# A change to a kernel

A Trainium2 kernel in raw Bass. Each change is traced through the code before it is run; then its result is given, and at the end why.

## The inputs

From the reference program:

~~~python
D_MODEL = 1024
BATCH = 1
SEQ = 512
DEPTH = 1
GDN_HEADS = 8
GDN_HEAD_DIM = 128
GDN_WIDTH = GDN_HEADS * GDN_HEAD_DIM
GDN_CHUNK = 64
CONV_K = 5
DIL_GROUPS = ((128, 1), (512, 4), (2048, 16))
DIL_N_GROUPS = 3
DIL_HEADS_PER_GROUP = 4
DIL_HEADS = DIL_N_GROUPS * DIL_HEADS_PER_GROUP
DIL_HEAD_DIM = 128
DIL_WIDTH = DIL_HEADS * DIL_HEAD_DIM
DIL_OUT_WIDTH = DIL_HEADS_PER_GROUP * DIL_HEAD_DIM
DIL_BLOCK = 64
REL_BUCKETS = 32
REL_MAX_DIST = 1024
D_FF = 4 * D_MODEL
EPS = 1e-6
NEG = -1e30
C_QA = 0
C_KA = C_QA + GDN_WIDTH
C_VA = C_KA + GDN_WIDTH
C_ZA = C_VA + GDN_WIDTH
C_AF = C_ZA + GDN_WIDTH
C_AB = C_AF + GDN_HEADS
C_BF = C_AB + GDN_HEADS
C_BB = C_BF + GDN_HEADS
C_QB = C_BB + GDN_HEADS
C_KB = C_QB + DIL_WIDTH
C_VB = C_KB + DIL_WIDTH
C_GA = C_VB + DIL_WIDTH
C_GB = C_GA + D_MODEL
IN_COLS = C_GB + D_MODEL
DEPTH_2 = 2
GRID_W = 64
ROPE_THETA = 10000.0
HEAD_DIM = 64
BLOCK = 128
WINDOW = 128
A_HEADS = 6
A_KV_HEADS = 2
B_HEADS = 6
B_KV_HEADS = 2
C_HEADS = 4
def setup_inputs(seed=0):
    out = dict(first_inputs(seed))
    for name, value in second_inputs(seed + 1).items():
        if name != "x":
            out[name + "_2"] = value
    return out
def setup_inputs(seed=0):
    import zlib
    import numpy as np
    out = dict(_drawn_inputs(seed))
    spreads = {}
    factors = {'norm_g_2': 8.0,
     'a_q_norm_2': 8.0,
     'a_k_norm_2': 8.0,
     'b_sink_2': 8.0,
     'c_q_norm_2': 8.0,
     'c_kv_norm_2': 8.0,
     'final_g_2': 2.668}
    for name, (base, spread) in spreads.items():
        noise = np.random.default_rng([zlib.crc32(name.encode()), seed]).standard_normal(out[name].shape)
        drawn = base * np.exp(spread * noise) if base else spread * noise
        out[name] = __import__('jax').numpy.asarray(drawn.astype(out[name].dtype))
    for name, factor in factors.items():
        out[name] = (out[name] * factor).astype(out[name].dtype)
    return out
~~~

## The kernel

This version passes the check below. Parts that the changes do not touch are left out, as marked.

~~~python
from contextlib import ExitStack
import math
import numpy as np
import concourse.bass as bass
from concourse import mybir
F32 = mybir.dt.float32
F32R = mybir.dt.float32r
ALU = mybir.AluOpType
ACT = mybir.ActivationFunctionType
AX = mybir.AxisListType.X
P = 128
S = 512
TT = S // P
D = 1024
KO = D // P
FF = 4 * D
EPS = 1e-6
# ... lines 18 to 22 left out
LAYERS = 2
RAW_SLOTS = 4
SPLIT_SLOTS = 3
SLOT = KO * 256
BANKS = 8
# ... lines 28 to 41 left out
    for half in range(2):
        out += [(f"GA{half}", KO, 512), (f"WA{half}", KO, 512), (f"GB{half}", KO, 512), (f"WB{half}", 4, 512)]
    out += [(f"WO{i}", KO, 512) for i in range(2)]
    for hf in range(2):
# ... lines 46 to 77 left out
    for at, rel, ok in ((0, o1, np.abs(o1) <= 64), (1024, o2 * 4, np.abs(o2) <= 64),
                        (1280, o2 * 4, (o2 % 4 == 0) & (np.abs(o2) <= 4 * 64))):
# ... lines 80 to 98 left out
    row, col = i[:, None], i[None, :]
    ident = np.eye(P, dtype=np.float32)
# ... lines 101 to 105 left out
        low = ((row // b) % 2 == 1) & (col // b == row // b - 1)
# ... lines 107 to 110 left out
    tabs = []
# ... lines 112 to 131 left out
def build(nc, xT, cols, base, gdnc, tabs, wgate, relb, sel, small, wts, out, scratch, old):
    subs = sub_list()
    offs = np.concatenate([[0], np.cumsum([P * k * n for _, _, k, n in subs])])
    table, banks, frees = {}, {}, {}
    known, old_banks, old_frees = old if old else ({}, {}, {})
    ctx = ExitStack()
    with ctx:
        def sb(name, shape):
            return ctx.enter_context(nc.sbuf_tensor(name, shape, F32))
        def sem(name):
            return ctx.enter_context(nc.semaphore(name))
        psum = [ctx.enter_context(nc.psum_tensor(f"bank{i}", [P, 512], F32)) for i in range(BANKS)]
# ... lines 144 to 149 stand in the diff
            def stage(self, s, barrier=True):
                i = STAGES.index(s)
                if i and self.who != "pool":
                    table[("end", STAGES[i - 1], self.who)] = (sems[STAGES[i - 1], self.who], self.n)
                self.sem, self.n = sems[s, self.who], 0
                for w in ("pe", "act", "dve"):
                    if i and barrier:
                        self.wait_ge(*at(("end", STAGES[i - 1], w)))
                if s == "zgate" and barrier:
                    self.wait_ge(*at(("end", "gdn", "pool")))
            def last(self):
                return self.sem, self.n
            def wait_ge(self, s, v):
                if v > self.seen.get(s.name, 0):
                    self.seen[s.name] = v
                    self.eng.wait_ge(s, v)
            def did(self, *labels, free=None):
                self.n += 1
                for l in labels:
                    assert l not in table, l
                    table[l] = (self.sem, self.n)
                if free:
                    frees.setdefault(free, []).append((self.sem, self.n))
                return self.sem, 1
        def at(label):
            if not known:
                return psum_sem, 0
            s, v = known[label]
            return byname[s], v
        byname = {s.name: s for s in sems.values()}
        psum_sem = sems["load", "pe"]
        XH = [ctx.enter_context(nc.sbuf_tensor(f"x_part{i}", [P, KO, S], F32R)) for i in range(2)]
# ... lines 182 to 185 left out
        BASE = sb("BASE", [P, 3 * P])
        COL = sb("COL", [P, NCOL])
        ident, ones, bones = (BASE[:, i * P:(i + 1) * P] for i in range(3))
        STAT = sb("STAT", [P, 8 * 64 + 1])
        def wk(at, *shape):
            n = int(np.prod(shape))
            v = WK[:, at:at + n]
            if len(shape) == 2:
                return v.rearrange("p (a b) -> p a b", b=shape[1])
            if len(shape) == 3:
                return v.rearrange("p (a b c) -> p a b c", b=shape[1], c=shape[2])
            return v
        def col(name, i=0, n=1):
            a = COLS[name][0] + i
            return COL[:, a:a + n]
        def parts(name, at, *shape):
            n = int(np.prod(shape))
            out = []
            for i in range(2):
                t = nc.alloc_sbuf_tensor_at(name=f"{name}{i}", shape=[P, *shape], dtype=F32R, offset=wk_base + 4 * (at + i * n))
                out.append(t)
            return out
        XT = wk(8192, KO, S)
# ... lines 209 to 240 left out
        out_done = sem("out_done")
# ... lines 242 to 256 left out
        def weights(chunk, c):
            i = next(i for i, (n, c0, k, m) in enumerate(subs) if n == chunk and c0 <= c < c0 + m)
            _, c0, k, n = subs[i]
            q["pe"].wait_ge(*at(("split", i)))
            return [w.rearrange("p (k n) -> p k n", n=n) for w in (high_part(i), low_part(i))], c - c0, i
        rounded = [0]
        def ahead(chunk=None, c=0, upto=None):
            act = q["act"]
            if upto is None:
                upto = next(i for i, (n, c0, k, m) in enumerate(subs) if n == chunk and c0 <= c < c0 + m) + SPLIT_SLOTS
                if upto < first_after_gdn + SPLIT_SLOTS:
                    upto = min(upto, first_after_gdn - 1)
            while rounded[0] <= min(upto, len(subs) - 1):
                i = rounded[0]
                if i >= SPLIT_SLOTS:
                    act.wait_ge(*at(("subfree", i - SPLIT_SLOTS)))
                act.wait_ge(*at(("w", i)))
                act.eng.activation(high_part(i), raw_part(i), ACT.Copy).then_inc(*act.did(("hi", i)))
                rounded[0] += 1
        def used(i):
            table[("subfree", i)] = q["pe"].last()
        block = ctx.enter_context(nc.Block())
        q = {}
        def job(name, pool=range(BANKS)):
            pe = q["pe"]
            turn = turns.get(tuple(pool), 0)
            turns[tuple(pool)] = turn + 1
            bank = pool[turn % len(pool)]
            for s, v in old_frees.get(tenant.get(bank), []):
                pe.wait_ge(byname[s], v)
            if known and bank in tenant:
                assert tenant[bank] in old_frees, ("never freed", tenant[bank])
            tenant[bank] = name
            banks[name] = bank
            return psum[bank]
        turns, tenant = {}, {}
        def ps(name):
            return psum[old_banks.get(name, 0)]
        def fm(name, chunk, c0, src, bank=None, start=True, stop=True, need=None):
            pe = q["pe"]
            W, c, i = weights(chunk, c0)
            b = bank if bank is not None else job(name)
            kn = len(src[0])
            for k in range(kn):
                if need:
                    pe.wait_ge(*at(need(k)))
                for n, (w, x) in enumerate(((0, 0), (0, 1), (1, 0))):
                    mm = pe.eng.matmul(b[:, :], W[w][:, k, c:c + P], src[x][k], start=start and k == 0 and n == 0,
                                       stop=stop and k == kn - 1 and n == 2)
            mm.then_inc(*pe.did(*([("pe", name)] if stop else [])))
            used(i)
        def tm(bank, lo, chunk, c0, n, src, labels=()):
            pe = q["pe"]
            W, c, i = weights(chunk, c0)
            for k in range(KO):
                for j, (w, x) in enumerate(((0, 0), (1, 0), (0, 1))):
                    mm = pe.eng.matmul(bank[:, lo:lo + n], src[x](k), W[w][:, k, c:c + n], start=k == 0 and j == 0,
                                       stop=k == KO - 1 and j == 2)
            mm.then_inc(*pe.did(*labels))
            used(i)
# ... lines 317 to 327 stand in the diff
            SQ = norm_mem(nm)[0]
            for k in range(n):
# ... lines 330 to 336 stand in the diff
                for done in need(k):
                    act.wait_ge(*done)
# ... lines 339 to 342 left out
            act.eng.activation(STAT[:, 512:513], col("one"), ACT.Ln).then_inc(*act.did())
            act.wait_ge(*at(("pe", nm)))
            act.eng.activation(RSB, ps(nm)[:, :], ACT.Ln, bias=col("eps"), scale=1.0 / D)\
# ... lines 346 to 356 stand in the diff
            def low(k):
# ... lines 358 to 372 stand in the diff
        GC_ = wk(12288, 18 * P)
        QF = wk(14592, HEADS, S)
        KF = wk(18688, HEADS, S)
        VTOK = wk(22784, TT, HEADS, P)
        KTOK = wk(26880, TT, HEADS, P)
        OTOK = wk(30976, TT, HEADS, P)
# ... lines 379 to 386 left out
        WGS = parts("w_gate_part", 19200, KO, 32)
        GF = wk(19712, S)
# ... lines 389 to 407 left out
        def gates_sum_pe():
# ... lines 409 to 412 left out
            for t in range(TT):
# ... lines 414 to 416 left out
                mm = pe.eng.matmul(b[:, 64 + t * 16:64 + t * 16 + 16], ones, Gg[:, t, :], start=True, stop=True)
            mm.then_inc(*pe.did(("pe", "gc")))
        def load_act():
            act = q["act"]
            act.stage("load")
            act.wait_ge(*at("const"))
            def arrived(k):
# ... lines 424 to 430 stand in the diff
            act.eng.activation(EA, col("a_log", 0, 16), ACT.Exp).then_inc(*act.did("ea"))
# ... lines 432 to 535 left out
                    act.eng.activation(RS2[:, i, :], ps(("ss", c, i))[:, :], ACT.Ln, bias=col("eps"))\
# ... lines 537 to 556 left out
                    act.eng.activation(SQ2[:, i, :], dst_tile(c, i), ACT.Square).then_inc(*act.did(("sq", c, i)))
# ... lines 558 to 615 left out
                    .then_inc(*dve.did(("scaled", c, i), *([("ktile", c, i)] if c >= 2 else [])))
        T_, U_, P_, A_, QM_ = range(5)
# ... lines 618 to 903 left out
        QB = wk(26880, 3, S)
        KB = wk(28416, 3, S)
        VB = wk(29952, TT, 3 * P)
        LG = wk(31488, 2, 768)
        PT = wk(33024, 2, 768)
        BI = wk(34560, 2, 768)
        BR = wk(12288, 1536)
        VF = wk(12288, 3, S)
# ... lines 912 to 1103 left out
                V.tensor_scalar(DST[:, n, 1:2], DST[:, n, 0:1], -1.0, None, ALU.mult).then_inc(*dve.did(("nm", n)))
            def scaled(n):
                dve.wait_ge(*at(("pr", n)))
                V.reciprocal(DRI[:, n:n + 1], DST[:, n, 2:3]).then_inc(*dve.did())
                dve.wait_ge(*dve.last())
                V.tensor_scalar(LG[:, n % 2, :], LG[:, n % 2, :], DRI[:, n:n + 1], None, ALU.mult).then_inc(*dve.did(("pn", n)))
# ... lines 1110 to 1162 left out
        def merge_dve():
# ... lines 1164 to 1166 left out
            for half in range(2):
# ... lines 1168 to 1172 left out
                for i in range(4):
# ... lines 1174 to 1177 left out
                    V.tensor_tensor(TM[:, i, :], TM[:, i, :], SG[:, i, :], ALU.add).then_inc(*dve.did(("mg", half, 1, i)))
                for i in range(4):
                    dve.wait_ge(*at(("mgh", half, i)))
# ... lines 1181 to 1230 stand in the diff
                    for i in range(4):
                        fm(("f2", hf, 4 * half + i), f"F2{hf}{half}{kb}", i * P, [[x[:, kb * KO + k, :] for k in range(KO)] for x in FT],
                           bank=bs[i], start=kb == 0, stop=kb == 1, need=lambda k: ("fl", hf, kb * KO + k))
        def ff_act(hf):
            act = q["act"]
            act.stage(f"ff{hf + 1}")
            for j in range(HF):
                act.wait_ge(*at(("relu", hf, j)))
                act.eng.activation(FT[0][:, j, :], RL[:, j % 4, :], ACT.Square).then_inc(*act.did(("fh", hf, j)))
                if j % 2:
# ... lines 1241 to 1248 stand in the diff
            dve.stage(f"ff{hf + 1}")
            def low(j):
                r = RL[:, j % 4, :]
                dve.wait_ge(*at(("fh", hf, j)))
                V.tensor_tensor(r, r, r, ALU.mult).then_inc(*dve.did())
                dve.wait_ge(*dve.last())
# ... lines 1255 to 1261 stand in the diff
            for k in range(KO):
# ... lines 1263 to 1283 stand in the diff
        UQ = SMALL[:, 0:768].rearrange("p (k n) -> p k n", k=2)
        UKV = SMALL[:, 768:1280]
        LST = wk(36864, 256)
        QKF = wk(15360, 8, S)
        CQ = wk(19456, 4, S)
        CK = wk(21504, 4, S)
# ... lines 1290 to 1295 stand in the diff
        LGP = SQL
        SC_A, SC_C = 64 ** -0.5, 96 ** -0.5
        def attention_heads():
# ... lines 1299 to 1305 left out
            for h in range(4):
                out.append((CQ[0:96, h, :], CK[0:96, h, :], 256 + 64 * h, 768 + 64 * h, SC_C, "C", h))
            return [out[i] for i in (12, 6, 0, 7, 1, 8, 2, 13, 9, 3, 10, 4, 14, 11, 5, 15)]
# ... lines 1309 to 1330 stand in the diff
                pe.wait_ge(*at((L, "qn", i)))
                b = job((L, "rot", i))
                E.matmul(b[:, :], tab("ra") if i < 4 else tab("rb"), QKF[:, i, :], start=True, stop=True).then_inc(*pe.did(("pe", (L, "rot", i))))
# ... lines 1334 to 1387 left out
            def av(n, t):
# ... lines 1389 to 1394 left out
                for j, k in enumerate(ks):
                    mm = E.matmul(ob[:, t * 64:(t + 1) * 64], PTB[:, t % 2, j * P:(j + 1) * P], VT2[:, k, vc:vc + 64], start=j == 0, stop=j == len(ks) - 1)
# ... lines 1397 to 1406 left out
            for j in range(KO):
                b = job((L, "mt", j))
                pe.wait_ge(*at((L, "otm")))
                for t in range(TT):
# ... lines 1411 to 1432 stand in the diff
                act.wait_ge(*at(("pe", (L, "ass", i))))
                A.activation(RSL[:, i, :], ps((L, "ass", i))[:, :], ACT.Ln, bias=col("eps"), scale=1.0 / 64).then_inc(*act.did(free=(L, "ass", i)))
# ... lines 1435 to 1455 stand in the diff
                act.wait_ge(*at((L, "anorm")))
                A.activation(RSL[:, i, :], ps((L, "css", i))[:, :], ACT.Ln, bias=col("eps"), scale=1.0 / m).then_inc(*act.did(free=(L, "css", i)))
            act.wait_ge(*act.last())
            for i in range(2):
# ... lines 1460 to 1466 stand in the diff
                A.activation(CQ[0:96, h, :], ps((L, "uq", h))[0:96, :], ACT.Copy).then_inc(*act.did((L, "cqc", h), free=(L, "uq", h)))
# ... lines 1468 to 1470 left out
            for t in range(TT):
                act.wait_ge(*at(("pe", (L, "uv", t))))
                A.activation(VT2[:, t, 256:512], ps((L, "uv", t))[:, 0:256], ACT.Copy).then_inc(*act.did(free=(L, "uv", t)))
            for g in range(2):
# ... lines 1475 to 1481 stand in the diff
            steps = len(heads) * TT
            for i in range(steps + 2):
                if i < steps:
# ... lines 1485 to 1492 left out
                    src = LGB[:, t, 0:w] if kind == "B" else ps((L, "l", n, t))[:, 0:w]
# ... lines 1494 to 1496 left out
                    if t == TT - 1 and kind == "B":
                        A.activation(LST[:, 32 + 4 * (n % 2):36 + 4 * (n % 2)], LST[:, 8 * (n % 2) + 4:8 * (n % 2) + 8], ACT.Exp,
                                     bias=col("sink", 6 * l + h)).then_inc(*act.did((L, "esink", n)))
                if i >= 2 and i % 2 == 0:
# ... lines 1501 to 1510 stand in the diff
                e.wait_ge(*at((L, "av", *((n, t - 2) if t >= 2 else (n - 1, t + 2)))))
            w = P * (4 if heads[n][5] != "B" else 2 if t in (0, 3) else 3)
            dst, src = PTB[:, t % 2, 0:w], ps((L, "pt", n, t))[:, 0:w]
            ins = e.eng.activation(dst, src, ACT.Copy) if e.who == "act" else e.eng.tensor_copy(dst, src)
            ins.then_inc(*e.did((L, "ptc", n, t), free=(L, "pt", n, t)))
        LGB = CL.rearrange("p a b -> p (a b)")[:, 0:12 * P].rearrange("p (a b) -> p a b", b=3 * P)
        def lay_dve(l):
# ... lines 1518 to 1526 stand in the diff
                g = col("aqn" if i < 3 else "akn", l)
# ... lines 1528 to 1533 stand in the diff
                V.tensor_tensor(dst[0:m], dst[0:m], c[0:m], ALU.mult).then_inc(*dve.did())
                dve.wait_ge(*dve.last())
                V.tensor_tensor(dst[0:m], dst[0:m], tmp[0:m], ALU.add).then_inc(*dve.did(*lab))
            for i in range(4):
                dve.wait_ge(*at(("pe", (L, "ass", i))))
# ... lines 1539 to 1544 stand in the diff
                g = col("cqn", 2 * l + i) if i < 2 else col("ckvn", l)
                V.scalar_tensor_tensor(out=CL[0:m, i, :], in0=CL[0:m, i, :], scalar=g[0:m], in1=RSL[0:m, i // 2, :], op0=ALU.mult, op1=ALU.mult)\
# ... lines 1547 to 1576 left out
                V.tensor_reduce(mx, src, AX, ALU.max).then_inc(*dve.did(**({} if kind == "B" else dict(free=(L, "l", n, t)))))
# ... lines 1578 to 1581 left out
                    V.tensor_scalar(nm, mx, -1.0, None, ALU.mult).then_inc(*dve.did((L, "nm", n, t)))
                else:
                    V.tensor_scalar(nm, mx, -sc, None, ALU.mult).then_inc(*dve.did((L, "nm", n, t)))
# ... lines 1585 to 1601 left out
            for i in range(steps + 6):
# ... lines 1603 to 1606 left out
                if i >= 5 and (i - 5) % TT == TT - 1:
# ... lines 1608 to 1620 stand in the diff
            eng.dma_start(COL[:, :], cols).then_inc(const_in, 16)
            for i in range(KO // 2):
                eng.dma_start(XT[:, 2 * i:2 * i + 2, :], xT.rearrange("(k p) s -> p k s", p=P)[:, 2 * i:2 * i + 2, :]).then_inc(x_in[i], 16)
# ... lines 1624 to 1626 left out
            for i, (_, _, k, n) in enumerate(subs):
# ... lines 1628 to 1632 left out
                src = wts[int(offs[i]):int(offs[i + 1])].rearrange("(p n) -> p n", p=P)
# ... lines 1634 to 1637 left out
        def _(eng):
# ... lines 1639 to 1647 left out
            ff_pe(1)
# ... lines 1649 to 1655 stand in the diff
            load_act()
# ... lines 1657 to 1663 left out
            ff_act(1)
# ... lines 1665 to 1674 stand in the diff
            load_dve()
# ... lines 1676 to 1682 left out
            ff_dve(1)
# ... lines 1684 to 1690 stand in the diff
            def low(i):
                pool.wait_ge(*at(("hi", i)))
                eng.tensor_tensor(low_part(i), raw_part(i), high_part(i).bitcast(F32), ALU.subtract).then_inc(w_split, 1)
            for i in range(first_after_gdn):
# ... lines 1695 to 1702 stand in the diff
              relb=(BUCKETS + 1, 12), sel=(BUCKETS + 1, 1536), small=(LAYERS, P, 1280))
def make_program(new):
    old = None
    for _ in range(2):
# ... lines 1707 to 1716 left out
    A = np.asarray
# ... lines 1718 to 1725 left out
    get = {}
# ... lines 1727 to 1735 left out
        for kb in range(4):
            get[f"F2{kb // 2}{i}{kb % 2}"] = w_ff2[kb * D:(kb + 1) * D, i * 512:(i + 1) * 512]
    for hh in range(4):
        for nm, c in (("q", C_QB), ("k", C_KB), ("v", C_VB)):
# ... lines 1740 to 1774 left out
    base, gdnc, tabs = shape_constants()
# ... lines 1776 to 1782 left out
    return dict(xT=np.ascontiguousarray(A(x)[0].T), cols=cols, base=base, gdnc=gdnc, tabs=tabs, wgate=tiled(w_in[:, C_AF:C_QB]).reshape(P, KO * 32),
                relb=np.concatenate([A(rel_bias), np.ones((1, 12), np.float32)], 0), sel=bias_selectors(), small=small, wts=wts)
# ... lines 1785 to 1791 left out
~~~

## The check

Each version is built for the chip and then run in the instruction-level simulator with its race detector on. The run must end, and the outputs must be finite and agree with the reference within bounds. A version can fail by a data race, a semaphore race, a deadlock, NaN or inf, wrong values, a read of memory that it has not written, or a refusal by the build. The simulator fills memory that was never written with NaN and refuses most reads of bytes that still belong to an earlier tile.

## Change 1, to the kernel above

~~~diff
--- before.py
+++ after.py
@@ -144,6 +144,7 @@
         STAGES = ["load", "qkv", "gdn", "zgate", "dil", "merge", "proj", "ff1", "ff2", "lay0", "lay1"]
         sems = {(s, e): sem(f"{s}_{e}_done") for s in STAGES for e in ("pe", "act", "dve")}
         sems["gdn", "pool"] = sem("gdn_pool_done")
+        sems["proj", "pool"] = sem("row_factors_done")
         class Queue:
             def __init__(self, eng, who):
                 self.eng, self.who, self.seen, self.n = eng, who, {}, 0
@@ -317,11 +318,8 @@
         HTS = [[x[:, k, :] for k in range(KO)] for x in XH]
         def tokens(t):
             return [lambda k, x=x: x[:, k, t * P:(t + 1) * P] for x in XH]
-        NORM_AT = dict(load=(14592, 16640, 17152), proj=(12288, 35072, 35584), ff2=(12288, 35072, 35584),
-                       lay=(12288, 14336, 29696), final=(12288, 14336, 29696))
         def norm_mem(nm):
-            a, b, c = NORM_AT[{"n1": "load", "npost": "proj", "nmlp": "proj", "npost2": "ff2", "nf": "final"}.get(nm, "lay")]
-            return wk(a, 4, S), wk(b, S), wk(c, 2, S)
+            return wk(14592, 4, S), wk(16640, S), wk(17152, 2, S)
         def pe_norm(nm, n=KO):
             pe = q["pe"]
             b = job(nm)
@@ -330,7 +328,7 @@
                 pe.wait_ge(*at((nm, "sq", k)))
                 pe.eng.matmul(b[:, :], ones, SQ[:, k % 4, :], start=k == 0, stop=k == n - 1)\
                     .then_inc(*pe.did((nm, "sqused", k), *([("pe", nm)] if k == n - 1 else [])))
-        def act_norm(nm, src, need=lambda k: (), n=KO, split=False, before_sum=lambda: None):
+        def act_norm(nm, src, need=lambda k: (), n=KO, before_sum=lambda: None):
             act = q["act"]
             SQ, RSB, _ = norm_mem(nm)
             for k in range(n):
@@ -346,11 +344,10 @@
                 .then_inc(*act.did(free=nm))
             act.wait_ge(*act.last())
             act.eng.activation(RSB, RSB, ACT.Exp, scale=-0.5).then_inc(*act.did((nm, "rs")))
-            if split:
-                for k in range(KO):
-                    act.wait_ge(*at((nm, "tmp", k)))
-                    act.eng.activation(XH[0][:, k, :], norm_mem(nm)[2][:, k % 2, :], ACT.Copy).then_inc(*act.did((nm, "hi", k)))
-        def dve_norm(nm, src, wcol, dst=None):
+            for k in range(KO):
+                act.wait_ge(*at((nm, "tmp", k)))
+                act.eng.activation(XH[0][:, k, :], norm_mem(nm)[2][:, k % 2, :], ACT.Copy).then_inc(*act.did((nm, "hi", k)))
+        def dve_norm(nm, src, wcol):
             dve = q["dve"]
             _, RSB, TMP = norm_mem(nm)
             dve.wait_ge(*at((nm, "rs")))
@@ -358,15 +355,118 @@
                 dve.wait_ge(*at((nm, "hi", k)))
                 dve.eng.tensor_tensor(XH[1][:, k, :], TMP[:, k % 2, :], XH[0][:, k, :].bitcast(F32), ALU.subtract).then_inc(*dve.did((nm, "h", k)))
             for k in range(KO):
-                if dst is None and k >= 2:
+                if k >= 2:
                     low(k - 2)
                     dve.wait_ge(*dve.last())
-                o = dst[:, k, :] if dst is not None else TMP[:, k % 2, :]
-                dve.eng.scalar_tensor_tensor(out=o, in0=src[:, k, :], scalar=col(wcol, k), in1=RSB,
+                dve.eng.scalar_tensor_tensor(out=TMP[:, k % 2, :], in0=src[:, k, :], scalar=col(wcol, k), in1=RSB,
                                              op0=ALU.mult, op1=ALU.mult).then_inc(*dve.did((nm, "tmp", k)))
-            if dst is None:
-                low(KO - 2)
-                low(KO - 1)
+            low(KO - 2)
+            low(KO - 1)
+        ROWS = {nm: STAT[:, 16 * i:16 * i + 16] for i, nm in enumerate(("npost", "nmlp", "npost2", "lay0", "lay1", "nf"))}
+        HALF = STAT[:, 120:124]
+        def squares(nm):
+            a = {"npost": 12288, "nmlp": 18688, "npost2": 12288, "lay0": 25600, "lay1": 25600, "nf": 12288}[nm]
+            return wk(a, 4 if nm in ("npost", "npost2", "nf") else KO, S)
+        def total(nm):
+            return wk(35072, S) if nm in ("npost", "npost2") else wk(14336, S) if nm == "nf" else squares(nm)[:, 0, :]
+        def act_square(nm, k, src):
+            act = q["act"]
+            SQ = squares(nm)
+            n = SQ.shape[1]
+            if k >= n:
+                act.wait_ge(*at((nm, "added", max(k - n, 1))))
+            act.eng.activation(SQ[:, k % n, :], src, ACT.Square, scale=D ** -0.5).then_inc(*act.did((nm, "sq", k)))
+        def dve_add(nm, k):
+            dve = q["dve"]
+            SQ, ACC = squares(nm), total(nm)
+            n = SQ.shape[1]
+            dve.wait_ge(*at((nm, "sq", k)))
+            if k == 1:
+                dve.wait_ge(*at((nm, "sq", 0)))
+            else:
+                dve.wait_ge(*at((nm, "added", k - 1)))
+            dve.eng.tensor_tensor(ACC, SQ[:, 0, :] if k == 1 else ACC, SQ[:, k % n, :], ALU.add).then_inc(*dve.did((nm, "added", k)))
+        def pe_rows(nm, last_apart):
+            pe = q["pe"]
+            b = job((nm, "rows"))
+            SQ = squares(nm)
+            terms = [(total(nm), (nm, "added", KO - 1 - last_apart))]
+            if last_apart:
+                terms.append((SQ[:, (KO - 1) % SQ.shape[1], :], (nm, "sq", KO - 1)))
+            for j, (x, ready) in enumerate(terms):
+                pe.wait_ge(*at(ready))
+                for t in range(TT):
+                    mm = pe.eng.matmul(b[:, 4 * j + t:4 * j + t + 1], x[:, t * P:(t + 1) * P], ones[:, 0:1], start=True, stop=True)
+                mm.then_inc(*pe.did(("pe", (nm, "sum", j))))
+        def dve_rows(nm, last_apart):
+            dve = q["dve"]
+            b = ps((nm, "rows"))
+            R = ROWS[nm]
+            dve.wait_ge(*at(("pe", (nm, "sum", 0))))
+            dve.eng.tensor_scalar(R[:, 0:4], b[:, 0:4], EPS, None, ALU.add).then_inc(*dve.did(*([] if last_apart else [(nm, "ss")])))
+            if last_apart:
+                dve.wait_ge(*at(("pe", (nm, "sum", 1))))
+                dve.wait_ge(*dve.last())
+                dve.eng.tensor_tensor(R[:, 0:4], R[:, 0:4], b[:, 4:8], ALU.add).then_inc(*dve.did((nm, "ss")))
+        def pool_rows(nm):
+            pool = q["pool"]
+            pool.wait_ge(*at((nm, "ss")))
+            pool.eng.tensor_tensor(ROWS[nm][:, 8:12], ROWS[nm][:, 0:4], HALF, ALU.pow).then_inc(*pool.did((nm, "rows")))
+        def pe_spread(nm):
+            pe = q["pe"]
+            b = psum[banks[(nm, "rows")]]
+            pe.wait_ge(*at((nm, "rows")))
+            for t in range(TT):
+                mm = pe.eng.matmul(b[:, t * P:(t + 1) * P], ROWS[nm][:, 8 + t:9 + t].broadcast_to([P, P]), ident, start=True, stop=True)
+            mm.then_inc(*pe.did(("pe", (nm, "rs"))))
+        def act_spread(nm, dst):
+            act = q["act"]
+            act.wait_ge(*at(("pe", (nm, "rs"))))
+            act.eng.activation(dst, ps((nm, "rows"))[:, :], ACT.Copy).then_inc(*act.did((nm, "rs"), free=(nm, "rows")))
+        def late_high(nm, k, wcol, need):
+            act = q["act"]
+            act.wait_ge(*need)
+            act.eng.activation(XH[0][:, k, :], XT[:, k, :], ACT.Copy, scale=col(wcol, k)).then_inc(*act.did((nm, "hi", k)))
+        def late_low(nm, k, wcol):
+            dve = q["dve"]
+            dve.wait_ge(*at((nm, "hi", k)))
+            dve.eng.scalar_tensor_tensor(out=XH[1][:, k, :], in0=XT[:, k, :], scalar=col(wcol, k), in1=XH[0][:, k, :].bitcast(F32),
+                                         op0=ALU.mult, op1=ALU.subtract).then_inc(*dve.did((nm, "h", k)))
+        def residual_dve(nm, new, src, wcol, gain):
+            dve = q["dve"]
+            V = dve.eng
+            dve.wait_ge(*at(("pe", (nm, "rs"))))
+            RS = ps((nm, "rows"))[:, :]
+            for k in range(KO):
+                y = src[:, k, :]
+                if gain:
+                    op = V.scalar_tensor_tensor(out=y, in0=y, scalar=col(gain, k), in1=RS, op0=ALU.mult, op1=ALU.mult)
+                else:
+                    dve.wait_ge(*at((nm, "y", k)))
+                    op = V.tensor_tensor(y, y, RS, ALU.mult)
+                op.then_inc(*dve.did(free=(nm, "rows") if k == KO - 1 else None))
+                dve.wait_ge(*dve.last())
+                V.tensor_tensor(XT[:, k, :], XT[:, k, :], y, ALU.add).then_inc(*dve.did((nm, "x", k)))
+                if k:
+                    late_low(new, k - 1, wcol)
+            late_low(new, KO - 1, wcol)
+            for k in range(1, KO):
+                dve_add(new, k)
+        def fm4(names, chunk, src, need):
+            pe = q["pe"]
+            halves = [weights(chunk, c) for c in (0, 256)]
+            bs = [job(n) for n in names]
+            for k in range(len(src[0])):
+                pe.wait_ge(*at(need(k)))
+                for j, b in enumerate(bs):
+                    W, c, _ = halves[j // 2]
+                    c = j % 2 * P
+                    for n, (w, x) in enumerate(((0, 0), (0, 1), (1, 0))):
+                        mm = pe.eng.matmul(b[:, :], W[w][:, k, c:c + P], src[x][k], start=k == 0 and n == 0,
+                                           stop=k == len(src[0]) - 1 and n == 2)
+            mm.then_inc(*pe.did(*[("pe", n) for n in names]))
+            for _, _, i in halves:
+                used(i)
         GT = wk(18432, TT, 32)
         WRKG = [[wk(g * 2560 + i * 512, 4, P) for i in range(5)] for g in range(4)]
         ST = wk(10240, 4, 4, P)
@@ -424,7 +524,7 @@
                 if k == 6:
                     ahead(upto=0)
                 return [(x_in[k // 2], 16)]
-            act_norm("n1", XT, need=arrived, split=True, before_sum=lambda: ahead(upto=1))
+            act_norm("n1", XT, need=arrived, before_sum=lambda: ahead(upto=1))
         def gates_act():
             act = q["act"]
             a, e1, l1 = SM[0], SM[1], SM[2]
@@ -1181,50 +1281,55 @@
                     V.tensor_tensor(MG[1][:, 4 * half + i, :], TM[:, i, :], MG[0][:, 4 * half + i, :].bitcast(F32), ALU.subtract)\
                         .then_inc(*dve.did(("mgl", 4 * half + i)))
         Y = wk(14592, KO, S)
-        def res_act(nm, jobs):
-            act = q["act"]
-            def copy(k):
-                act.wait_ge(*at(("pe", jobs[k])))
-                act.eng.activation(Y[:, k, :], ps(jobs[k])[:, :], ACT.Copy).then_inc(*act.did((nm, "y", k), free=jobs[k]))
-                if k % 2:
-                    ahead(f"WO{k // 4}", (k - 1) % 4 * P)
-                return [act.last()]
-            act_norm(nm, Y, need=copy)
-        def res_dve(nm, wcol):
-            dve = q["dve"]
-            V = dve.eng
-            RSB = norm_mem(nm)[1]
-            dve.wait_ge(*at((nm, "rs")))
-            for k in range(KO):
-                V.scalar_tensor_tensor(out=Y[:, k, :], in0=Y[:, k, :], scalar=col(wcol, k), in1=RSB, op0=ALU.mult, op1=ALU.mult).then_inc(*dve.did())
-                dve.wait_ge(*dve.last())
-                V.tensor_tensor(XT[:, k, :], XT[:, k, :], Y[:, k, :], ALU.add).then_inc(*dve.did((nm, "x", k)))
         def proj_pe():
             pe = q["pe"]
             pe.stage("proj", barrier=False)
             for i in range(KO):
                 fm(("wo", i), f"WO{i // 4}", i % 4 * P, [[x[:, k, :] for k in range(KO)] for x in MG],
                    need=lambda k: ("mgl", k))
-            pe_norm("npost")
-            pe_norm("nmlp")
+            pe_rows("npost", True)
+            pe_spread("npost")
         def proj_act():
-            q["act"].stage("proj")
-            res_act("npost", [("wo", k) for k in range(KO)])
-            act_norm("nmlp", XT, need=lambda k: [at(("npost", "x", k))], split=True)
+            act = q["act"]
+            act.stage("proj")
+            for k in range(KO):
+                act.wait_ge(*at(("pe", ("wo", k))))
+                act_square("npost", k, ps(("wo", k))[:, :])
+                act.eng.activation(Y[:, k, :], ps(("wo", k))[:, :], ACT.Copy, scale=col("ln_mix_post", k))\
+                    .then_inc(*act.did(("npost", "y", k), free=("wo", k)))
+                if k % 2 and k < KO - 1:
+                    ahead(f"WO{k // 4}", (k - 1) % 4 * P)
+            for k in range(KO):
+                late_high("nmlp", k, "ln_mlp_pre", at(("npost", "x", k)))
+                act_square("nmlp", k, XT[:, k, :])
+            ahead("WO1", 2 * P)
+            act_spread("nmlp", RSM)
         def proj_dve():
-            q["dve"].stage("proj")
-            q["dve"].wait_ge(*at("x1"))
-            res_dve("npost", "ln_mix_post")
-            dve_norm("nmlp", XT, "ln_mlp_pre")
+            dve = q["dve"]
+            dve.stage("proj")
+            dve.wait_ge(*at("x1"))
+            for k in range(1, KO - 1):
+                dve_add("npost", k)
+            dve_rows("npost", True)
+            residual_dve("npost", "nmlp", Y, "ln_mlp_pre", None)
+            dve_rows("nmlp", False)
         HF = FF // P // 2
         FT = parts("f_part", 14592, HF, S)
         RL = wk(12288, 4, S)
         Y2 = wk(30976, KO, S)
+        RSM = wk(35584, S)
         def ff_pe(hf):
             pe = q["pe"]
             pe.stage(f"ff{hf + 1}", barrier=False)
+            if hf == 0:
+                fm4([("f1", 0, j) for j in range(4)], "F10", HTS, lambda k: ("nmlp", "h", k))
             for j in range(HF):
-                fm(("f1", hf, j), f"F1{(hf * HF + j) // 4}", j % 4 * P, HTS, need=lambda k: ("nmlp", "h", k))
+                if hf or j >= 4:
+                    fm(("f1", hf, j), f"F1{(hf * HF + j) // 4}", j % 4 * P, HTS)
+                if hf == 0 and j == 4:
+                    pe_rows("nmlp", False)
+                if hf == 0 and j == 5:
+                    pe_spread("nmlp")
             for half in range(2):
                 bs = [job(("f2", hf, 4 * half + i)) for i in range(4)]
                 for kb in range(2):
@@ -1241,8 +1346,16 @@
                     ahead(f"F1{(hf * HF + j) // 4}", (j - 1) % 4 * P)
             for half in range(2):
                 for kb in range(2):
-                    ahead(f"F2{hf}{half}{kb}", 0)
-                    ahead(f"F2{hf}{half}{kb}", 256)
+                    if hf and kb:
+                        for i in range(4):
+                            k = 4 * half + i
+                            act.wait_ge(*at(("y2", k)))
+                            act_square("npost2", k, Y2[:, k, :])
+                            if i % 2 and k < KO - 1:
+                                ahead(f"F2{hf}{half}{kb}", i // 2 * 256)
+                    else:
+                        ahead(f"F2{hf}{half}{kb}", 0)
+                        ahead(f"F2{hf}{half}{kb}", 256)
         def ff_dve(hf):
             dve = q["dve"]
             V = dve.eng
@@ -1255,7 +1368,9 @@
                 V.tensor_tensor(FT[1][:, j, :], r, FT[0][:, j, :].bitcast(F32), ALU.subtract).then_inc(*dve.did(("fl", hf, j)))
             for j in range(HF):
                 dve.wait_ge(*at(("pe", ("f1", hf, j))))
-                V.tensor_scalar(RL[:, j % 4, :], ps(("f1", hf, j))[:, :], 0.0, None, ALU.max).then_inc(*dve.did(("relu", hf, j), free=("f1", hf, j)))
+                dve.wait_ge(*at(("nmlp", "rs")))
+                V.scalar_tensor_tensor(out=RL[:, j % 4, :], in0=ps(("f1", hf, j))[:, :], scalar=0.0, in1=RSM,
+                                       op0=ALU.max, op1=ALU.mult).then_inc(*dve.did(("relu", hf, j), free=("f1", hf, j)))
                 if j:
                     low(j - 1)
             low(HF - 1)
@@ -1263,21 +1378,21 @@
                 dve.wait_ge(*at(("pe", ("f2", hf, k))))
                 if hf:
                     V.tensor_tensor(Y2[:, k, :], ps(("f2", hf, k))[:, :], Y2[:, k, :], ALU.add).then_inc(*dve.did(("y2", k), free=("f2", hf, k)))
+                    if 2 <= k:
+                        dve_add("npost2", k - 1)
                 else:
                     V.tensor_copy(Y2[:, k, :], ps(("f2", hf, k))[:, :]).then_inc(*dve.did(free=("f2", hf, k)))
         def ffn_pe():
-            pe_norm("npost2")
+            pe_rows("npost2", True)
+            pe_spread("npost2")
         def ffn_act():
-            act_norm("npost2", Y2, need=lambda k: [at(("y2", k))])
+            for k in range(KO):
+                late_high("lay0", k, "norm_g0", at(("npost2", "x", k)))
+                act_square("lay0", k, XT[:, k, :])
+            ahead("F2111", 256)
         def ffn_dve():
-            dve = q["dve"]
-            V = dve.eng
-            RSB = norm_mem("npost2")[1]
-            dve.wait_ge(*at(("npost2", "rs")))
-            for k in range(KO):
-                V.scalar_tensor_tensor(out=Y2[:, k, :], in0=Y2[:, k, :], scalar=col("ln_mlp_post", k), in1=RSB, op0=ALU.mult, op1=ALU.mult).then_inc(*dve.did())
-                dve.wait_ge(*dve.last())
-                V.tensor_tensor(XT[:, k, :], XT[:, k, :], Y2[:, k, :], ALU.add).then_inc(*dve.did(("residual", 0, k)))
+            dve_rows("npost2", True)
+            residual_dve("npost2", "lay0", Y2, "norm_g0", "ln_mlp_post")
         TABS = wk(31744, NTAB)
         tab = lambda n: TABS[:, TAB[n][0]:TAB[n][0] + TAB[n][1]]
         SMALL = wk(35584, 2 * 384 + 512)
@@ -1290,6 +1405,8 @@
         VT2 = wk(23552, TT, 512)
         GTM = wk(25600, TT, D)
         OTM = GTM
+        MIX = parts("mix_part", 15360, KO, S)
+        RSB = wk(14336, S)
         CL = wk(29696, 4, S)
         SQL = wk(12288, 4, S)
         RSL = CQ
@@ -1309,22 +1426,32 @@
         heads = attention_heads()
         LOGIT_BANKS, TURN_BANKS, OUT_BANKS = (0, 1, 2, 3), (4, 5), (6, 7)
         PTB = wk(14336, 2, S)
-        def residual(l):
-            return lambda k: [at(("residual", l, k))]
         def lay_pe(l):
             pe = q["pe"]
             E = pe.eng
             L = f"lay{l}"
-            pe_norm((L, "n"))
             pe.stage(L, barrier=False)
-            for nm in "AB":
+            if l:
                 for i in range(4):
-                    fm((L, nm, i), f"L{l}{nm}", i * P, HTS, need=lambda k: ((L, "n"), "h", k))
-                if nm == "A":
-                    for i in range(4):
-                        pe.wait_ge(*at((L, "asq", i)))
-                        b = job((L, "ass", i))
-                        E.matmul(b[:, :], bones, SQL[:, i, :], start=True, stop=True).then_inc(*pe.did(("pe", (L, "ass", i))))
+                    fm((L, "A", i), f"L{l}A", i * P, HTS, need=lambda k: (L, "h", k))
+                    if i == 1:
+                        pe_rows(L, False)
+                    if i == 2:
+                        pe_spread(L)
+                fm((L, "B", 0), f"L{l}B", 0, HTS)
+                fm((L, "B", 1), f"L{l}B", P, HTS)
+            else:
+                fm4([(L, "A", i) for i in range(4)], f"L{l}A", HTS, lambda k: (L, "h", k))
+                fm((L, "B", 0), f"L{l}B", 0, HTS)
+                pe_rows(L, False)
+                fm((L, "B", 1), f"L{l}B", P, HTS)
+                pe_spread(L)
+            fm((L, "B", 2), f"L{l}B", 2 * P, HTS)
+            for i in range(4):
+                pe.wait_ge(*at((L, "asq", i)))
+                b = job((L, "ass", i))
+                E.matmul(b[:, :], bones, SQL[:, i, :], start=True, stop=True).then_inc(*pe.did(("pe", (L, "ass", i))))
+            fm((L, "B", 3), f"L{l}B", 3 * P, HTS)
             pe.wait_ge(*at("tabs"))
             pe.wait_ge(*at(("small", l)))
             for i in range(8):
@@ -1411,22 +1538,19 @@
                     mm = E.transpose(b[:, t * P:(t + 1) * P], OTM[:, t, j * P:(j + 1) * P], ident)
                 mm.then_inc(*pe.did(("pe", (L, "mt", j))))
             for i in range(KO):
-                fm((L, "O", i), f"L{l}O{i // 4}", i % 4 * P, HTS, need=lambda k: (L, "mix", k))
+                fm((L, "O", i), f"L{l}O{i // 4}", i % 4 * P, [[x[:, k, :] for k in range(KO)] for x in MIX], need=lambda k: (L, "mix", k))
         def lay_act(l):
             act = q["act"]
             A = act.eng
             L = f"lay{l}"
-            act_norm((L, "n"), XT, need=residual(l), split=True)
             act.stage(L)
             if l == 0:
                 act.eng.dma_start(TABS, tabs).then_inc(tabs_in, 16)
             act.eng.dma_start(SMALL, small[l]).then_inc(small_in[l], 16)
+            act_spread(L, RSB)
             for i in range(4):
-                act.wait_ge(*at(("pe", (L, "A", i))))
-                act.wait_ge(*at(("pe", (L, "n"))))
-                A.activation(SQL[:, i, :], ps((L, "A", i))[:, :], ACT.Square).then_inc(*act.did((L, "asq", i)))
-                act.wait_ge(*act.last())
-                A.activation(QKF[:, i, :], ps((L, "A", i))[:, :], ACT.Copy).then_inc(*act.did((L, "ac", i), free=(L, "A", i)))
+                act.wait_ge(*at((L, "ac", i)))
+                A.activation(SQL[:, i, :], QKF[:, i, :], ACT.Square).then_inc(*act.did((L, "asq", i)))
                 if i % 2:
                     ahead(f"L{l}A", (i - 1) * P)
             for i in range(4):
@@ -1435,21 +1559,14 @@
             act.wait_ge(*act.last())
             for i in range(4):
                 A.activation(RSL[:, i, :], RSL[:, i, :], ACT.Exp, scale=-0.5).then_inc(*act.did((L, "ars", i)))
-            for i in range(4):
-                act.wait_ge(*at(("pe", (L, "B", i))))
-                A.activation(QKF[:, 4 + i, :], ps((L, "B", i))[:, :], ACT.Copy).then_inc(*act.did((L, "qn", 4 + i), free=(L, "B", i)))
-                if i % 2:
-                    ahead(f"L{l}B", (i - 1) * P)
+            ahead(f"L{l}B", 0)
+            ahead(f"L{l}B", 2 * P)
             for i, m in enumerate((P, 64, P)):
-                act.wait_ge(*at(("pe", (L, "C", i))))
                 act.wait_ge(*at((L, "ropes")))
-                A.activation(SQL[0:m, i, :], ps((L, "C", i))[0:m, :], ACT.Square).then_inc(*act.did((L, "csq", i)))
-                act.wait_ge(*act.last())
-                A.activation(CL[0:m, i, :], ps((L, "C", i))[0:m, :], ACT.Copy).then_inc(*act.did((L, "ccp", i), free=(L, "C", i)))
+                act.wait_ge(*at((L, "ccp", i)))
+                A.activation(SQL[0:m, i, :], CL[0:m, i, :], ACT.Square).then_inc(*act.did((L, "csq", i)))
                 if i == 1:
                     ahead(f"L{l}C", 0)
-            act.wait_ge(*at(("pe", (L, "C", 3))))
-            A.activation(CL[0:96, 3, :], ps((L, "C", 3))[0:96, :], ACT.Copy).then_inc(*act.did((L, "krc"), free=(L, "C", 3)))
             ahead(f"L{l}C", 256)
             for i, m in enumerate((192, 128)):
                 act.wait_ge(*at(("pe", (L, "css", i))))
@@ -1460,7 +1577,7 @@
                 A.activation(RSL[:, i, :], RSL[:, i, :], ACT.Exp, scale=-0.5).then_inc(*act.did((L, "crs", i)))
             for t in range(TT):
                 act.wait_ge(*at(("pe", (L, "V", t))))
-                A.activation(VT2[:, t, 0:256], ps((L, "V", t))[:, 0:256], ACT.Copy).then_inc(*act.did(free=(L, "V", t)))
+                A.activation(VT2[:, t, 0:256], ps((L, "V", t))[:, 0:256], ACT.Copy, scale=ROWS[L][:, 8 + t:9 + t]).then_inc(*act.did(free=(L, "V", t)))
             ahead(f"L{l}V", 0)
             for h in range(4):
                 act.wait_ge(*at(("pe", (L, "uq", h))))
@@ -1475,7 +1592,7 @@
                 ahead(f"L{l}G{g}", 0)
                 for t in range(TT):
                     act.wait_ge(*at(("pe", (L, "G", g, t))))
-                    A.activation(GTM[:, t, g * 512:(g + 1) * 512], ps((L, "G", g, t))[:, :], ACT.Silu).then_inc(*act.did(free=(L, "G", g, t)))
+                    A.activation(GTM[:, t, g * 512:(g + 1) * 512], ps((L, "G", g, t))[:, :], ACT.Silu, scale=ROWS[L][:, 8 + t:9 + t]).then_inc(*act.did(free=(L, "G", g, t)))
                 ahead(f"L{l}G{g}", 256)
             A.activation(LST[:, 192:204], col("sink", 0, 12), ACT.Copy).then_inc(*act.did((L, "ready_act")))
             act.wait_ge(*at((L, "ready")))
@@ -1501,10 +1618,18 @@
                     ptcopy(act, L, *divmod(i - 2, TT))
             for j in range(KO):
                 act.wait_ge(*at(("pe", (L, "mt", j))))
-                A.activation(XH[0][:, j, :], ps((L, "mt", j))[:, :], ACT.Copy).then_inc(*act.did((L, "mixh", j)))
-            for g in range(2):
-                for c in (0, 256):
-                    ahead(f"L{l}O{g}", c)
+                A.activation(MIX[0][:, j, :], ps((L, "mt", j))[:, :], ACT.Copy).then_inc(*act.did((L, "mixh", j)))
+            nl = f"lay{l + 1}" if l < LAYERS - 1 else "nf"
+            for k in range(KO):
+                if l < LAYERS - 1:
+                    late_high(nl, k, f"norm_g{l + 1}", at(("residual", l + 1, k)))
+                else:
+                    act.wait_ge(*at(("residual", l + 1, k)))
+                act_square(nl, k, XT[:, k, :])
+                if l == LAYERS - 1 and 4 <= k < 7:
+                    A.activation(OUT[:, k, :], XT[:, k, :], ACT.Copy, scale=col("final_g", k)).then_inc(*act.did(("outg", k)))
+                if k % 2:
+                    ahead(f"L{l}O{k // 4}", (k - 1) % 4 * P)
         def ptcopy(e, L, n, t):
             e.wait_ge(*at(("pe", (L, "pt", n, t))))
             if t >= 2 or n:
@@ -1518,9 +1643,17 @@
             dve = q["dve"]
             V = dve.eng
             L = f"lay{l}"
-            dve_norm((L, "n"), XT, f"norm_g{l}")
+            if l == 0:
+                dve_rows(L, False)
             dve.stage(L)
-            dve.wait_ge(*at("tabs"))
+            dve.wait_ge(*at((L, "rs")))
+            def scaled(dst, nm, m, *labels):
+                dve.wait_ge(*at(("pe", nm)))
+                V.tensor_tensor(dst[0:m], ps(nm)[0:m, :], RSB[0:m], ALU.mult).then_inc(*dve.did(*labels, free=nm))
+            for i in range(4):
+                scaled(QKF[:, i, :], (L, "A", i), P, (L, "ac", i))
+            for i in range(2):
+                scaled(QKF[:, 4 + i, :], (L, "B", i), P, (L, "qn", 4 + i))
             for i in range(4):
                 dve.wait_ge(*at((L, "ac", i)))
                 dve.wait_ge(*at((L, "ars", i)))
@@ -1528,6 +1661,9 @@
                 V.scalar_tensor_tensor(out=QKF[:, i, :], in0=QKF[:, i, :], scalar=g, in1=RSL[:, i, :], op0=ALU.mult, op1=ALU.mult)\
                     .then_inc(*dve.did((L, "qn", i)))
             table[(L, "anorm")] = (dve.sem, dve.n)
+            for i in range(2, 4):
+                scaled(QKF[:, 4 + i, :], (L, "B", i), P, (L, "qn", 4 + i))
+            dve.wait_ge(*at("tabs"))
             def rope(dst, rot, c, s, tmp, m, rel, lab):
                 dve.wait_ge(*at(("pe", rot)))
                 V.tensor_tensor(tmp[0:m], ps(rot)[0:m, :], s[0:m], ALU.mult).then_inc(*dve.did(free=rot))
@@ -1539,6 +1675,8 @@
             for i in range(8):
                 rope(QKF[:, i, :], (L, "rot", i), tab("ac" if i < 4 else "bc"), tab("asn" if i < 4 else "bs"), SQL[:, i % 4, :], P, None,
                      [(L, "ropes")] if i == 7 else [])
+            for i, m in enumerate((P, 64, P, 96)):
+                scaled(CL[:, i, :], (L, "C", i), m, (L, "krc") if i == 3 else (L, "ccp", i))
             for i, m in enumerate((P, 64, P)):
                 dve.wait_ge(*at((L, "ccp", i)))
                 dve.wait_ge(*at((L, "crs", i // 2)))
@@ -1608,13 +1746,25 @@
                     finish((i - 5) // TT)
             for j in range(KO):
                 dve.wait_ge(*at((L, "mixh", j)))
-                V.tensor_tensor(XH[1][:, j, :], ps((L, "mt", j))[:, :], XH[0][:, j, :].bitcast(F32), ALU.subtract)\
+                V.tensor_tensor(MIX[1][:, j, :], ps((L, "mt", j))[:, :], MIX[0][:, j, :].bitcast(F32), ALU.subtract)\
                     .then_inc(*dve.did((L, "mix", j), free=(L, "mt", j)))
+            nl = f"lay{l + 1}" if l < LAYERS - 1 else "nf"
             for k in range(KO):
                 dve.wait_ge(*at(("pe", (L, "O", k))))
                 V.tensor_tensor(XT[:, k, :], ps((L, "O", k))[:, :], XT[:, k, :], ALU.add)\
                     .then_inc(*dve.did(("residual", l + 1, k), free=(L, "O", k)))
-        OUT = wk(15360, KO, S)
+                if k and l < LAYERS - 1:
+                    late_low(nl, k - 1, f"norm_g{l + 1}")
+                if k > 1:
+                    dve_add(nl, k - 1)
+            if l < LAYERS - 1:
+                late_low(nl, KO - 1, f"norm_g{l + 1}")
+                dve_add(nl, KO - 1)
+                dve_rows(nl, False)
+            else:
+                dve_rows(nl, True)
+        OUT = wk(25600, KO, S)
+        RSF = wk(14848, S)
         @block.sync
         def _(eng):
             sp = Queue(eng, "sp")
@@ -1649,7 +1799,8 @@
             ffn_pe()
             lay_pe(0)
             lay_pe(1)
-            pe_norm("nf")
+            pe_rows("nf", True)
+            pe_spread("nf")
         @block.scalar
         def _(eng):
             q["act"] = act = Queue(eng, "act")
@@ -1665,10 +1816,11 @@
             ffn_act()
             lay_act(0)
             lay_act(1)
-            act_norm("nf", XT, need=residual(LAYERS))
-            act.wait_ge(*at(("nf", "tmp", KO - 1)))
-            eng.dma_start(out.rearrange("(k p) s -> p k s", p=P), OUT).then_inc(out_done, 16)
-            eng.wait_ge(out_done, 16)
+            act_spread("nf", RSF)
+            for k in (0, 1, 4, 2, 5, 3, 7, 6):
+                act.wait_ge(*at(("out", k)))
+                eng.dma_start(out.rearrange("(k p) s -> p k s", p=P)[:, k, :], OUT[:, k, :]).then_inc(out_done, 16)
+            eng.wait_ge(out_done, 16 * KO)
         @block.vector
         def _(eng):
             q["dve"] = Queue(eng, "dve")
@@ -1684,7 +1836,11 @@
             ffn_dve()
             lay_dve(0)
             lay_dve(1)
-            dve_norm("nf", XT, "final_g", OUT)
+            dve = q["dve"]
+            dve.wait_ge(*at(("pe", ("nf", "rs"))))
+            for k in (0, 1, 2, 3, 7):
+                eng.scalar_tensor_tensor(out=OUT[:, k, :], in0=XT[:, k, :], scalar=col("final_g", k), in1=ps(("nf", "rows"))[:, :],
+                                         op0=ALU.mult, op1=ALU.mult).then_inc(*dve.did(("out", k)))
         @block.gpsimd
         def _(eng):
             q["pool"] = pool = Queue(eng, "pool")
@@ -1695,8 +1851,19 @@
                 low(i)
             gdn_pool(low)
             table["end", "gdn", "pool"] = pool.last()
+            pool.stage("proj", barrier=False)
+            eng.memset(HALF, -0.5).then_inc(*pool.did())
+            pool.wait_ge(*pool.last())
+            rows_before = {("F11", 0): "npost", ("F11", 256): "nmlp", ("L0B", 0): "npost2", ("L0B", 256): "lay0", ("L1B", 0): "lay1"}
             for i in range(first_after_gdn + 2, len(subs)):
+                if subs[i][:2] in rows_before:
+                    pool_rows(rows_before[subs[i][:2]])
                 low(i)
+            pool_rows("nf")
+            pool.wait_ge(*at(("nf", "rs")))
+            for k in (4, 5, 6):
+                pool.wait_ge(*at(("outg", k)))
+                eng.tensor_tensor(OUT[:, k, :], OUT[:, k, :], RSF, ALU.mult).then_inc(*pool.did(("out", k)))
     names = lambda t: {k: (s.name, v) for k, (s, v) in t.items()}
     return names(table), banks, {k: [(s.name, v) for s, v in x] for k, x in frees.items()}
 SHAPES = dict(xT=(D, S), cols=(P, NCOL), base=(P, 3 * P), gdnc=(P, 18 * P), tabs=(P, NTAB), wgate=(P, KO * 32),
~~~

### Trace

1. Hunks in order.
- New semaphore `sems["proj", "pool"]`.
- `norm_mem` fixed at 14592/16640/17152; `act_norm` and `dve_norm` always split.
- New helpers: `ROWS`, `HALF` in `STAT`; `squares`, `total`, `act_square`, `dve_add`; `pe_rows`, `dve_rows`, `pe_spread`, `act_spread` on bank `(nm, "rows")`; `pool_rows` on `ROWS` and `HALF`; `late_high`, `late_low`, `residual_dve`, `fm4`.
- `load_act` drops `split`.
- `proj_*` use row sums; `RSM = wk(35584, S)`; `ff_pe` uses `fm4`.
- `ff_act` squares `Y2`; `ff_dve` scales relu by `RSM` and adds squares; `ffn_*` rewritten.
- `MIX` at 15360, `RSB` at 14336.
- `lay_pe` reordered; O reads `MIX`.
- `lay_act`: copies move to DVE `scaled`; V and G take a `ROWS` scale; tail squares.
- `lay_dve`: `scaled`, `MIX[1]`, tail adds; `OUT` at 25600, `RSF` at 14848.
- Endings: eight output DMAs; DVE writes k = 0,1,2,3,7; pool writes 4,5,6 and runs `pool_rows`.

2. Legality. `dve_rows` and `residual_dve` each take one PSUM input. Pool's new instructions touch only `STAT`, `OUT` and `RSF`, all SBUF. One semaphore is added. On `ALU.pow` on GpSimd and on a step-0 `broadcast_to` stationary operand the Trainium skill does not say.

3. Arithmetic. `Square` with `scale=D ** -0.5` gives x²/D; the ones column sums over partitions; `EPS` is added; the power -0.5 gives the factor per token. `pe_spread` computes out[m, n] = R[n], the factor along the token axis. Every matmul there has `start=True`, which clears bits and leaves data, so columns 0 to 7 survive. The F1, A, B, C, V and G products are linear in the ungained factor and are each scaled once afterwards.

4. Bank `("npost", "rows")`. PE writes columns 0:4 (sum 0), waits `("npost", "sq", 7)`, then writes 4:8. `dve_rows` reads `b[:, 0:4]` after only `("pe", (nm, "sum", 0))`. Nothing makes the sum 1 matmuls wait for that read, and the read does not wait for sum 1. DVE reads and PE writes one bank, all four quadrants, unordered. The Trainium skill, "PSUM — Partial Sum Buffer", states that two engines on the same bank × quadrant collide even at disjoint columns. This is an unordered pair in stage proj, and again for `npost2` and `nf`. Whether the detector counts disjoint columns of one bank as a conflict is not printed.

5. `pe_spread` overwrites the same bank after `(nm, "rows")` from pool, which waits `(nm, "ss")`, the last DVE read. That chain orders the overwrite.

6. Ring of squares, `npost`. Slots of 4 at 12288: k = 4 waits `added` max(0,1) = 1, which read slots 0 and 1; k = 5 waits `added` 1; k = 7 waits `added` 3. DVE runs `dve_add` for 1..6, `pe_rows` waits `added` 6. Labels agree. ACT reads `("wo", k)` twice; the free sits on the second instruction, and the ScalarE queue is FIFO.

7. `nmlp` squares at 18688..22784, beside `Y` 14592..18688. `FT[0]` spans 14592..22784, so `FT[0][:, 8..15]` overlays them. ACT writes `FT[0]` j after `relu` j, which waits `("nmlp", "rs")`, which follows `pe_rows`, which waited `added` 7. Closed by `dve.wait_ge(*at(("nmlp", "rs")))`.

8. Deadlock on weights in ff1. Before `act_spread("nmlp")` PE needs F10 (both halves) and F11 columns 0..255 (j = 4, 5). Let WO1 column 256 be sub w: `ahead("WO1", 2 * P)` rounds to w + 3, with F10 at w+1, w+2 and F11/0 at w+3. It needs `subfree` w, the last `wo` job. Pool runs `pool_rows("npost")` before `low` of F11/0 and `pool_rows("nmlp")` before F11/256. `pe_rows("nmlp")` comes after j = 4 and needs no later split. F10's second half needs rounding before `pe_spread("npost")` is not required; it is rounded by the final `ahead`, after `late_high`. Banks: four for `fm4`, j = 4, rows, j = 5 make seven, all with freed earlier tenants. No cycle.

9. `XH` overwrite in proj. `late_high` writes `XH[0]` after `("npost", "x", k)`, downstream of all `wo` matmuls on PE. In ffn it follows `pe_spread("npost2")`, after every F1 matmul in PE order. In `lay_act` it follows `residual`, after O jobs, which now read `MIX`. Ordered.

10. `npost2`. Squares at 12288 overlay `RL`. ACT square k waits `("y2", k)` on DVE, issued after `low(HF - 1)`; `y2` follows the f2 matmuls that waited `fl`. `total` at 35072 lies just past `Y2` (30976..35072) and ends at 35584. `residual_dve` rewrites `Y2[:, k]` after `rs`, which follows `added` 6 and `sq` 7. ACT waits `y2` 0 and 1 before the first `ahead` of (half 0, kb 1) and `y2` 2 and 3 before the second; those weights were rounded by the lookahead of 3 at kb 0. No stall.

11. `lay0` squares at 25600..29696 overlay `FT[1]`, dead after f2. `RSB` at 14336 is `PTB`; `scaled` ends before attention, where ACT waits `(L, "ready")`; the DVE side of that lies in lines left out. For l = 0 `dve_rows` precedes `dve.stage(L)`, and `act.stage(L)` waits for the end of DVE ff2, which includes `dve_rows`. That needs `pe_rows(L)`, after `fm4` of A and B0. Their weights: F2111/256 plus 3 gives L0A, L0A, L0B/0. Pool gives `npost2` rows before L0B/0. B1 uses the same sub. The chain resolves.

12. `RSL = CQ` is separate from `RSB`. `lay1` squares overlay `OTM`, read by the transposes before the O jobs; `residual` orders them. `act_spread("lay1", RSB)` follows the stage barrier.

13. Final norm. `act_spread("nf", RSF)` waits only `("pe", ("nf", "rs"))`, then ACT reads `ps(("nf", "rows"))[:, :]`. DVE waits the same label and reads `in1=ps(("nf", "rows"))[:, :]` five times. No wait links the two engines, and both start on the same increment. The same page states that ScalarE read against VectorE read on one bank × quadrant raises the collision. Here the bytes are the same and the overlap in time is direct.

14. Output. `OUT[:, 4..6]` written by ACT, scaled by pool after `outg` and `rs`. Each DMA waits `("out", k)`; `out_done` is awaited at the full 128. `RSF` 14848..15360 follows `total("nf")` 14336..14848 without overlap.

15. Weighing. No cycle, unwritten read or wrong factor appears in the printed lines. Two unordered cross-engine accesses to one PSUM bank stand: PE write against DVE read in `dve_rows` (step 4, met first, in proj), and ACT read against DVE read at the end (step 13). Neither has a closing line. A refusal of `pow` or the broadcast operand would come earlier but rests on nothing printed. The forecast is a data race as a PSUM bank conflict.

Verdict before the run: it fails with a data race (chance of passing: 24 in 100).

### Result

The version failed with a data race.

~~~text
PsumBankConflict: PSUM bank conflict (core 0): DVE READ(bank4) and the earlier PE WRITE(bank4) both use PSUM bank 4, partitions 0-31, and nothing orders them: the earlier instruction is PE instruction #4776 and engine DVE is only synchronized with PE instructions through #4772.
Prior Instruction I-5763 :  PE Matmult out=[dt.float32@bank4_set+7:[[512, 128], [1, 1]]] in=[dt.float32@BASE_set+128:[[384, 128], [1, 1]], dt.float32@WK_set+14208:[[37464, 128], [1, 128]]] start_tensor_calc=True stop_tensor_calc=True tile_size=(128, 128) tile_position=(0, 0)  update:S[proj_pe_done]++1
Current Instruction I-14643 : DVE TensorScalarPtr wait:S[proj_pe_done]>=9 out=[dt.float32@STAT_set:[[513, 128], [1, 4]]] in=[dt.float32@bank4_set:[[512, 128], [1, 4]], 0.000001] op0=AluOpType.add reverse0=False op1=AluOpType.bypass reverse1=False apply_transpose=False is_tensor_scalar_addr=False is_scalar_tensor_tensor=False is_tensor_tensor_scan=False negate_second_output=False  update:S[proj_dve_done]++1
~~~

## Trying a fix

Step 4 found it: PE I-5763, #4776, closes `npost` sum 1 in bank 4, while DVE I-14643 waits only for `proj_pe_done` 9, reaching #4772. A repair must hold that read until the last sum; step 13's unordered ACT and DVE reads need an order too.

~~~diff
--- before.py
+++ after.py
@@ -403,8 +403,7 @@
             b = ps((nm, "rows"))
             R = ROWS[nm]
-            dve.wait_ge(*at(("pe", (nm, "sum", 0))))
+            dve.wait_ge(*at(("pe", (nm, "sum", 1 if last_apart else 0))))
             dve.eng.tensor_scalar(R[:, 0:4], b[:, 0:4], EPS, None, ALU.add).then_inc(*dve.did(*([] if last_apart else [(nm, "ss")])))
             if last_apart:
-                dve.wait_ge(*at(("pe", (nm, "sum", 1))))
                 dve.wait_ge(*dve.last())
                 dve.eng.tensor_tensor(R[:, 0:4], R[:, 0:4], b[:, 4:8], ALU.add).then_inc(*dve.did((nm, "ss")))
@@ -1838,5 +1837,5 @@
             lay_dve(1)
             dve = q["dve"]
-            dve.wait_ge(*at(("pe", ("nf", "rs"))))
+            dve.wait_ge(*at(("nf", "rs")))
             for k in (0, 1, 2, 3, 7):
                 eng.scalar_tensor_tensor(out=OUT[:, k, :], in0=XT[:, k, :], scalar=col("final_g", k), in1=ps(("nf", "rows"))[:, :],
~~~

Both reads in `dve_rows` now follow every sum matmul, for `npost`, `npost2` and `nf`. The awaited `sq` 7 depends on no later DVE work, so no cycle arises. At the end DVE reads the bank only after `act_spread` has, and ACT waits for `("out", 0)` only afterwards. The main risk is a later fault in lay0 or lay1 that this one hid, in left-out lines, or a value outside the bounds; passing is likelier than not. Chance of passing: 74 in 100.

The patched version passed the check.

The run confirms the patch under the simulator, and the patched version was not run on a chip. It cures the fault: `dve_rows` reads the bank after both sums, and the final DVE reads follow `act_spread`. It gives up overlapping the `EPS` add with sum 1 and the final DVE products with ACT's copy. The wait for `("nf", "rs")` was not tested alone, and no run reported that pair. That a repair must hold the read until the last sum is too strict: the sum 1 matmuls could instead wait for the read of sum 0, or write to another bank.

## Why change 1 failed

The Trainium skill, "PSUM — Partial Sum Buffer", decides it: two engines on one bank × quadrant need ordering even at disjoint columns, two reads included. Before the change, `act_norm` waited on `("pe", nm)`, set by the last matmul into the bank, and DVE took the factor from `RSB` in SBUF. By that page, a chip raises `PSUM_COLLISION` and can return wrong reads whenever the two accesses overlap in time.

The trace in hindsight. Step 4 decided it. Step 8 is false on one point, which did not change the result: it says that F10's second half need not be rounded before `pe_spread("npost")` and is rounded by the final `ahead`, after `late_high`. The pool queue runs `low` of that half before `pool_rows("npost")`, which `pe_spread("npost")` waits for, so a rounding after `late_high` would have been a deadlock. By the step's own numbering the `ahead` at k = 5, for WO1 column 0 (sub w - 1), already rounds up to w + 2, which is that half. Step 3's remark that columns 0 to 7 survive holds among the sum matmuls only: `pe_spread` overwrites them, as step 5 has it.

The message settles step 4's doubt: the detector counts disjoint columns of one bank as a conflict. Step 2's doubts on `ALU.pow` and `broadcast_to` close for the build and simulator only, since both stand in the patched version. Step 13's pair was not reached before the patch, and the patched version orders it. Steps 8, 10 and 11 rested on the left-out sub list for their weight indices, and step 11 also on the unprinted DVE side of `(L, "ready")`.

To carry over. When a change puts two matmul results into different columns of one PSUM bank, check that every ScalarE or VectorE read of that bank is ordered, before or after, against each matmul into it that touches the same 32-partition quadrant. Check also that ScalarE and VectorE do not read one bank and quadrant unordered.
